# Moving the construction of the gated diagonal matrices in the expert loop from the Vector engine to the Scalar engine

A Trainium2 kernel in raw Bass, reviewed for correctness before it was run.

## The reference

~~~python
import jax, jax.numpy as jnp
from jax import lax
import numpy as np
D_MODEL = 1024
BATCH = 1
SEQ = 1024
DEPTH = 1
CHUNK = 64
N_META = 16
HEAD_DIM = 64
SB_HEADS = 8
SWA_HEADS = 8
SWA_KV_HEADS = 2
SWA_GROUP = SWA_HEADS // SWA_KV_HEADS
SB_WIDTH = SB_HEADS * HEAD_DIM
SWA_WIDTH = SWA_HEADS * HEAD_DIM
SWA_KV_WIDTH = SWA_KV_HEADS * HEAD_DIM
MIX_WIDTH = SB_WIDTH + SWA_WIDTH
IN_WIDTH = 3 * SB_WIDTH + SWA_WIDTH + 2 * SWA_KV_WIDTH
IN_SPLITS = (SB_WIDTH, 2 * SB_WIDTH, 3 * SB_WIDTH, 3 * SB_WIDTH + SWA_WIDTH,
             3 * SB_WIDTH + SWA_WIDTH + SWA_KV_WIDTH)
SB_BLOCK = 128
WINDOW = 128
WINDOW_CHUNKS = WINDOW // CHUNK
ROPE_THETA = 10000.0
PEER_HEADS = 8
PEER_N_KEYS = 128
PEER_N_EXPERTS = PEER_N_KEYS * PEER_N_KEYS
PEER_KEY_DIM = 128
PEER_HALF = PEER_KEY_DIM // 2
PEER_TOPK = 16
PEER_TOKEN_BLOCK = 128
RMS_EPS = 1e-6
kernel_name = 'hybrid_stickbreak_swa_sink_peer_block'
def rmsnorm(x, gain):
    xf = x.astype(jnp.float32)
    y = xf * lax.rsqrt(jnp.mean(xf * xf, axis=-1, keepdims=True) + RMS_EPS)
    return (y * gain.astype(jnp.float32)).astype(x.dtype)
def rope(x, pos):
    half = HEAD_DIM // 2
    inv_freq = ROPE_THETA ** (-jnp.arange(half, dtype=jnp.float32) / half)
    ang = pos.astype(jnp.float32)[:, None] * inv_freq[None, :]
    cos = jnp.cos(ang)[None, :, None, :]
    sin = jnp.sin(ang)[None, :, None, :]
    xf = x.astype(jnp.float32)
    x1, x2 = xf[..., :half], xf[..., half:]
    return jnp.concatenate([x1 * cos - x2 * sin, x2 * cos + x1 * sin], axis=-1).astype(x.dtype)
def stick_breaking_attention(q, k, v):
    L = q.shape[2]
    n_blk = -(-L // SB_BLOCK)
    pad = n_blk * SB_BLOCK - L
    padw = ((0, 0), (0, 0), (0, pad), (0, 0))
    q, k, v = jnp.pad(q, padw), jnp.pad(k, padw), jnp.pad(v, padw)
    scale = HEAD_DIM ** -0.5
    outs = []
    for i in range(n_blk):
        kv_len = (i + 1) * SB_BLOCK
        q_i = q[:, :, i * SB_BLOCK:kv_len]
        k_i, v_i = k[:, :, :kv_len], v[:, :, :kv_len]
        z = jnp.einsum('bhqd,bhkd->bhqk', q_i, k_i).astype(jnp.float32) * scale
        t_idx = i * SB_BLOCK + jnp.arange(SB_BLOCK)
        s_idx = jnp.arange(kv_len)
        mask = s_idx[None, :] < t_idx[:, None]
        log_fail = jnp.where(mask, -jax.nn.softplus(z), 0.0)
        later_fail = lax.cumsum(log_fail, axis=3, reverse=True) - log_fail
        w = jnp.where(mask, jnp.exp(jax.nn.log_sigmoid(z) + later_fail), 0.0)
        outs.append(jnp.einsum('bhqk,bhkd->bhqd', w.astype(v.dtype), v_i))
    return jnp.concatenate(outs, axis=2)[:, :, :L]
def _sink_attend(qx, kx, vx, mask, sink):
    s = jnp.einsum('bcqkgd,bcskd->bckgqs', qx, kx).astype(jnp.float32) * (HEAD_DIM ** -0.5)
    s = jnp.where(mask[None, :, None, None, None, :], s, -jnp.inf)
    sk = jnp.broadcast_to(sink[None, None, :, :, None, None], s.shape[:-1] + (1,))
    p = jax.nn.softmax(jnp.concatenate([s, sk], axis=-1), axis=-1)[..., :-1]
    return jnp.einsum('bckgqs,bcskd->bcqkgd', p.astype(vx.dtype), vx)
def sliding_window_sink_attention(q, k, v, sinks):
    B, L = q.shape[0], q.shape[1]
    n_real = L - N_META
    nc = n_real // CHUNK
    n_prev = WINDOW_CHUNKS - 1
    sink = sinks.astype(jnp.float32).reshape(SWA_KV_HEADS, SWA_GROUP)
    qg = q.reshape(B, L, SWA_KV_HEADS, SWA_GROUP, HEAD_DIM)
    o_meta = _sink_attend(qg[:, None, :N_META], k[:, None, :N_META], v[:, None, :N_META],
                          jnp.ones((1, N_META), dtype=bool), sink)
    o_meta = o_meta.reshape(B, N_META, SWA_WIDTH)
    qr = qg[:, N_META:].reshape(B, nc, CHUNK, SWA_KV_HEADS, SWA_GROUP, HEAD_DIM)
    def band(t):
        tc = t[:, N_META:].reshape(B, nc, CHUNK, SWA_KV_HEADS, HEAD_DIM)
        tp = jnp.pad(tc, ((0, 0), (n_prev, 0), (0, 0), (0, 0), (0, 0)))
        win = jnp.concatenate([tp[:, j:j + nc] for j in range(WINDOW_CHUNKS)], axis=2)
        meta = jnp.broadcast_to(t[:, None, :N_META], (B, nc, N_META, SWA_KV_HEADS, HEAD_DIM))
        return jnp.concatenate([meta, win], axis=2)
    offset = jnp.repeat(jnp.arange(WINDOW_CHUNKS) - n_prev, CHUNK)
    valid = (jnp.arange(nc)[:, None] + offset[None, :]) >= 0
    mask = jnp.concatenate([jnp.ones((nc, N_META), dtype=bool), valid], axis=1)
    o_real = _sink_attend(qr, band(k), band(v), mask, sink).reshape(B, n_real, SWA_WIDTH)
    return jnp.concatenate([o_meta, o_real], axis=1)
def hybrid_mixer(h, ln, w_in, sb_norm, swa_norm, sinks, w_out):
    B, L = h.shape[0], h.shape[1]
    xn = rmsnorm(h, ln)
    proj = xn @ w_in
    qa, ka, va, qb, kb, vb = jnp.split(proj, IN_SPLITS, axis=-1)
    heads_a = lambda t: t.reshape(B, L, SB_HEADS, HEAD_DIM).transpose(0, 2, 1, 3)
    o_a = stick_breaking_attention(heads_a(qa), heads_a(ka), heads_a(va))
    o_a = o_a.transpose(0, 2, 1, 3).reshape(B, L, SB_WIDTH)
    pos = jnp.arange(L)
    qb = rope(qb.reshape(B, L, SWA_HEADS, HEAD_DIM), pos)
    kb = rope(kb.reshape(B, L, SWA_KV_HEADS, HEAD_DIM), pos)
    vb = vb.reshape(B, L, SWA_KV_HEADS, HEAD_DIM)
    o_b = sliding_window_sink_attention(qb, kb, vb, sinks)
    o = jnp.concatenate([rmsnorm(o_a, sb_norm), rmsnorm(o_b, swa_norm)], axis=-1)
    return o @ w_out
def peer_ffn(x, w_query, sub_keys, expert_u, expert_v):
    B, S, D = x.shape
    T = B * S
    n_blk = -(-T // PEER_TOKEN_BLOCK)
    t = jnp.pad(x.reshape(T, D), ((0, n_blk * PEER_TOKEN_BLOCK - T), (0, 0)))
    t = t.reshape(n_blk, PEER_TOKEN_BLOCK, D)
    def block(tb):
        q = (tb @ w_query).reshape(PEER_TOKEN_BLOCK, PEER_HEADS, 2, PEER_HALF)
        s = jnp.einsum('thpd,hpnd->thpn', q, sub_keys)
        s1, i1 = lax.top_k(s[:, :, 0], PEER_TOPK)
        s2, i2 = lax.top_k(s[:, :, 1], PEER_TOPK)
        cand_s = (s1[..., :, None] + s2[..., None, :]).reshape(PEER_TOKEN_BLOCK, PEER_HEADS, PEER_TOPK * PEER_TOPK)
        cand_i = (i1[..., :, None] * PEER_N_KEYS + i2[..., None, :]).reshape(PEER_TOKEN_BLOCK, PEER_HEADS, PEER_TOPK * PEER_TOPK)
        top_s, pos = lax.top_k(cand_s, PEER_TOPK)
        idx = jnp.take_along_axis(cand_i, pos, axis=-1)
        g = jax.nn.softmax(top_s.astype(jnp.float32), axis=-1)
        u = expert_u[idx]
        act = jax.nn.gelu(jnp.einsum('thkd,td->thk', u, tb).astype(jnp.float32), approximate=False)
        coef = (g * act).astype(tb.dtype)
        return jnp.einsum('thk,thkd->td', coef, expert_v[idx])
    out = lax.map(block, t).reshape(n_blk * PEER_TOKEN_BLOCK, D)[:T]
    return out.reshape(B, S, D)
def setup_inputs(seed: int = 0) -> dict:
    key = jax.random.key(seed)
    ks = jax.random.split(key, 16)
    f32 = jnp.float32
    nrm = lambda k, shape, s: jax.random.normal(k, shape, f32) * s
    return {
        'x': nrm(ks[0], (BATCH, SEQ, D_MODEL), 1.0),
        'meta_tokens': nrm(ks[1], (N_META, D_MODEL), 1.0),
        'ln_mix': 1.0 + nrm(ks[2], (DEPTH, D_MODEL), 0.02),
        'w_in': nrm(ks[3], (DEPTH, D_MODEL, IN_WIDTH), D_MODEL ** -0.5),
        'sb_out_norm': 1.0 + nrm(ks[4], (DEPTH, SB_WIDTH), 0.02),
        'swa_out_norm': 1.0 + nrm(ks[5], (DEPTH, SWA_WIDTH), 0.02),
        'sinks': nrm(ks[6], (DEPTH, SWA_HEADS), 0.5),
        'w_out': nrm(ks[7], (DEPTH, MIX_WIDTH, D_MODEL), MIX_WIDTH ** -0.5),
        'ln_ffn': 1.0 + nrm(ks[8], (DEPTH, D_MODEL), 0.02),
        'peer_query': nrm(ks[9], (DEPTH, D_MODEL, PEER_HEADS * PEER_KEY_DIM), D_MODEL ** -0.5),
        'peer_sub_keys': nrm(ks[10], (DEPTH, PEER_HEADS, 2, PEER_N_KEYS, PEER_HALF), PEER_HALF ** -0.5),
        'expert_u': nrm(ks[11], (DEPTH, PEER_N_EXPERTS, D_MODEL), D_MODEL ** -0.5),
        'expert_v': nrm(ks[12], (DEPTH, PEER_N_EXPERTS, D_MODEL), 0.1),
        'final_norm': 1.0 + nrm(ks[13], (D_MODEL,), 0.02),
    }
def reference(x, meta_tokens, ln_mix, w_in, sb_out_norm, swa_out_norm, sinks, w_out,
              ln_ffn, peer_query, peer_sub_keys, expert_u, expert_v, final_norm):
    b = x.shape[0]
    meta = jnp.broadcast_to(meta_tokens.astype(x.dtype)[None], (b, N_META, D_MODEL))
    h = jnp.concatenate([meta, x], axis=1)
    for layer in range(DEPTH):
        h = h + hybrid_mixer(h, ln_mix[layer], w_in[layer], sb_out_norm[layer],
                             swa_out_norm[layer], sinks[layer], w_out[layer])
        if layer == DEPTH - 1:
            h = h[:, N_META:]
        h = h + peer_ffn(rmsnorm(h, ln_ffn[layer]), peer_query[layer], peer_sub_keys[layer],
                         expert_u[layer], expert_v[layer])
    return rmsnorm(h, final_norm)
_drawn_inputs = setup_inputs
def setup_inputs(seed=0):
    import zlib
    import numpy as np
    out = dict(_drawn_inputs(seed))
    spreads = {}
    factors = {'sb_out_norm': 17.387,
     'swa_out_norm': 16.875,
     'sinks': 8.0,
     'ln_ffn': 30.244,
     'final_norm': 7.559}
    for name, (base, spread) in spreads.items():
        noise = np.random.default_rng([zlib.crc32(name.encode()), seed]).standard_normal(out[name].shape)
        drawn = base * np.exp(spread * noise) if base else spread * noise
        out[name] = __import__('jax').numpy.asarray(drawn.astype(out[name].dtype))
    for name, factor in factors.items():
        out[name] = (out[name] * factor).astype(out[name].dtype)
    return out
~~~

## The kernel before

This version passed the check below.

Parts that the change does not touch are left out, as marked.

~~~python
from contextlib import ExitStack
import numpy as np
import concourse.bass as bass
from concourse import mybir
F32 = mybir.dt.float32
U32 = mybir.dt.uint32
ALU = mybir.AluOpType
ACT = mybir.ActivationFunctionType
AX = mybir.AxisListType
P = 128
D = 1024
SEQ = 1024
META = 16
HD = 64
HEADS = 8
PAIRS = HEADS // 2
DC = D // P
NT = SEQ // P
L = SEQ + META
QKW = 3 * P
VW = HEADS * HD + P
CHUNK = 64
WIN = META + 3 * CHUNK
PREV = META + CHUNK
KCOLS = META + CHUNK + SEQ
EPS = 1e-6
QSCALE = HD ** -0.5
NKEYS = 128
NEXP = NKEYS * NKEYS
TOPK = 16
PH = 8
K = PH * TOPK
NEG = -1e30
NB = 8
GRP = 2
NG = K // GRP
SEGS = []
# ... lines 38 to 42 left out
NC = _at
# ... lines 44 to 52 left out
LAST = PAIRS - 1
EARLY, LATE = units_of(0, 512), units_of(512, SEQ)
LAST_TO = 512 + P
LAST_EARLY, LAST_LATE = units_of(0, LAST_TO), units_of(LAST_TO, SEQ)
# ... lines 57 to 59 left out
SPANS = ((0, 512), (512, 512), (SEQ, META))
KEY_BANKS = (2, 3, 6, 7)
AHEAD = 2
ZB = 4
SPB = 4
assert len(EARLY) % 2 == 0
LATE_AT = [34 + 5 * _u // 4 for _u in range(len(LATE))]
NL = len(LATE)
HEAD_AT = (0, 2, 4, 5, 7, 9, 10)
LKB = 6
NLADD = sum(u[0] < NT for u in LATE)
# ... lines 71 to 75 left out
C_IOTA = 6 * P
C_WM = C_IOTA + NC
C_GAIN = C_WM + 2 * WIN
C_LNM = C_GAIN + 8
C_ALL = C_LNM + DC
# ... lines 81 to 92 left out
def block_program(nc, x, meta, w_pair, w_v, w_kb, consts, rope_cs, w_out, sinks, ln_ffn, fnorm,
                  w_query, keys_t, experts, out):
    with ExitStack() as ctx:
        def sb(name, words):
            return ctx.enter_context(nc.sbuf_tensor(name, [P, words], F32))
        def sem(name):
            return ctx.enter_context(nc.semaphore(name))
        def scratch(name, shape):
            return nc.dram_tensor(name, shape, F32, kind="Internal").ap()
# ... lines 102 to 109 left out
        ps = ctx.enter_context(nc.psum_tensor("ps", [P, 8, 512], F32))
# ... lines 111 to 124 left out
        keysT = grid(sb("keysT", PH * NKEYS), PH)
        r_uv = sb("r_uv", NB * 2 * D)
        uv = grid(r_uv[:, :], NB)
        xnT_v, vall_v, xt_v = parts(r_uv, [DC * L, (NT + 1) * VW, 2 * D])
        xnT, vall, xt = grid(xnT_v, DC), grid(vall_v, NT + 1), grid(xt_v, 2)
# ... lines 130 to 145 left out
        (pT_v, ssb_v, sq_v, qT_v, hs, hnn, in_v, topv_v, topi_v, topf_v, cs_v, ci_v,
         lw1_v, tops_v, pos_v, posf_v, idxf, idxn, gn, actv, gel, idxcur, gcur, diag_v) = parts(r_wk, [
             2048, 2048, D, D, D, D, 512 + P + 512, 256, 256, 256, PH * NC, PH * NC,
             512, K, K, K, K, K, K, K, K, K, K, 4 * P])
        pT = pT_v.rearrange("p (a h n) -> p a h n", a=2, h=8)
        s_all = grid(pT_v, 2 * PH)
        ssb = grid(ssb_v[:, 0:HEADS * WIN], HEADS)
        sq = grid(sq_v, 8)
        hnT = grid(sq_v, DC)
        half = TOPK // 2 * NC
        eq_pT, eq_first = (
            [grid(view[:, at:at + half], TOPK // 2) for at in (0, step)]
            for view, step in ((pT_v, PH * NKEYS), (sq_v, half)))
        qT = grid(qT_v, PH)
        ob = grid(qT_v[:, 0:512], 4)
        qb_v, vown, oa_v = parts(in_v, [512, P, 512])
# ... lines 162 to 164 left out
        topi = grid(topi_v.bitcast(U32), 16)
        cs, ci = grid(cs_v, PH), grid(ci_v, PH)
        tops, posf = grid(tops_v, PH), grid(posf_v, PH)
        pos = grid(pos_v.bitcast(U32), PH)
        idxf3, gn3, gcur3 = grid(idxf, PH), grid(gn, PH), grid(gcur, PH)
        idxn_u, idxcur_u = idxn.bitcast(U32), idxcur.bitcast(U32)
        diag = grid(diag_v, 4)
        lq, *lkv = parts(in_v, [512] + [2 * P] * 2)
        lkv += parts(sq_v, [2 * P] * (LKB - 2))
# ... lines 174 to 184 left out
        r4 = small[:, 48:50]
        gsum = small[:, 50:58]
        onecol = small[:, 58:59]
        epscol = small[:, 59:60]
# ... lines 189 to 197 left out
        consts_in, side_in, wv_in, wkb_in = sem("consts_in"), sem("side_in"), sem("wv_in"), sem("wkb_in")
        x_in = [sem("x_in0"), sem("x_in1")]
        squared, scaled, turned, xT_ready = sem("squared"), sem("scaled"), sem("turned"), sem("xT_ready")
        xT_kept, v_summed, v_kept = sem("xT_kept"), sem("v_summed"), sem("v_kept")
        zeroed, k_summed, k_kept, k_turned, k_roped = (
            sem("zeroed"), sem("k_summed"), sem("k_kept"), sem("k_turned"), sem("k_roped"))
        side_out = sem("side_out")
        wpair_in, proj_summed, proj_kept, q_turned, q_roped = (
            sem("wpair_in"), sem("proj_summed"), sem("proj_kept"), sem("q_turned"), sem("q_roped"))
        vpair_ready, qb_out, qb_free, oa_out, oT_free, oT_ready = (
            sem("vpair_ready"), sem("qb_out"), sem("qb_free"), sem("oa_out"), sem("oT_free"),
            sem("oT_ready"))
        z_ready, abs_ready, log_ready, sp_ready, tri_done, acc_ready, w_ready, w_used = (
            sem("z_ready"), sem("abs_ready"), sem("log_ready"), sem("sp_ready"), sem("tri_done"),
            sem("acc_ready"), sem("w_ready"), sem("w_used"))
        eps_set = sem("eps_set")
        lq_in, lkv_in = sem("lq_in"), [sem(f"lkv_in{i}") for i in range(LKB)]
        lz_ready, llog_ready, lsp_ready, ltri_done, lacc_ready, lw_ready, lw_used = (
            sem("lz_ready"), sem("llog_ready"), sem("lsp_ready"), sem("ltri_done"),
            sem("lacc_ready"), sem("lw_ready"), sem("lw_used"))
        lo_ready, lo_out = sem("lo_ready"), sem("lo_out")
        wout_in, wq_in = sem("wout_in"), sem("wq_in")
        wout_scaled = sem("wout_scaled")
        tile_in, score_done, max_ready, exp_ready, p_ready = (
            sem("tile_in"), sem("score_done"), sem("max_ready"), sem("exp_ready"), sem("p_ready"))
        pt_done, pt_kept_a, pt_kept_v, ob_done, ob_ready, ssq_done, r2_ready = (
            sem("pt_done"), sem("pt_kept_a"), sem("pt_kept_v"), sem("ob_done"), sem("ob_ready"),
            sem("ssq_done"), sem("r2_ready"))
        mix_done, h2_ready, h2_squared, hn_ready = (
            sem("mix_done"), sem("h2_ready"), sem("h2_squared"), sem("hn_ready"))
        hnT_done, hnT_kept, qT_done, qT_kept, key_done, key_kept = (
            sem("hnT_done"), sem("hnT_kept"), sem("qT_done"), sem("qT_kept"), sem("key_done"),
            sem("key_kept"))
        oa_in, gate_in, gate_exp, routed = sem("oa_in"), sem("gate_in"), sem("gate_exp"), sem("routed")
        head_ready, head_in, head_exp = sem("head_ready"), sem("head_in"), sem("head_exp")
        rows_in = [sem(f"rows_in{i}") for i in range(NB)]
        idx_ready, dotted, gelu_ready, diag_ready, rows_used = (
            sem("idx_ready"), sem("dotted"), sem("gelu_ready"), sem("diag_ready"), sem("rows_used"))
        h2_copied, h2_free, h3_ready, h3_squared, out_ready, out_done = (
            sem("h2_copied"), sem("h2_free"), sem("h3_ready"), sem("h3_squared"), sem("out_ready"),
            sem("out_done"))
        passed = {}
        for name in ("pe", "act", "dve", "pool", "sp"):
            passed[name] = sem("passed_" + name)
        act_own, dve_own = sem("act_own"), sem("dve_own")
        def gate(eng, name, semaphore, value):
            eng.wait_ge(semaphore, value)
            eng.sem_inc(passed[name], 1)
        N_SIDE = 4
        block = ctx.enter_context(nc.Block())
        @block.sync
        def _(sp_eng):
            e = sp_eng
            e.dma_start(xt[:, 0, :], x[0:P, :]).then_inc(x_in[0], 16)
            e.dma_start(cst[:, :], consts).then_inc(consts_in, 16)
            e.dma_start(xt[:, 1, :], x[P:2 * P, :]).then_inc(x_in[1], 16)
            e.dma_start(wv[:, :, :], w_v).then_inc(wv_in, 16)
            e.dma_start(wkb[:, :, :], w_kb).then_inc(wkb_in, 16)
            e.dma_start(r_wq[:, DC * VW:DC * VW + 2 * L], rope_cs).then_inc(wkb_in, 16)
            e.dma_start(wpair[:, :, :], w_pair[0]).then_inc(wpair_in, 16)
            with nc.sync.Fori(1, NT // 2) as m:
                for u in range(2):
                    e.wait_ge(turned, 2 * m + u - 1)
                    e.dma_start(xt[:, u, :], x[bass.ds((2 * m + u) * P, P), :]).then_inc(x_in[u], 16)
            e.wait_ge(turned, NT - 1)
            e.dma_start(xt[0:META, 0, :], meta).then_inc(x_in[0], 16)
            e.dma_start(sinkb[:, :], sinks.partition_broadcast(P)).then_inc(side_in, 16)
            e.dma_start(lnb[:, :], ln_ffn.partition_broadcast(P)).then_inc(side_in, 16)
            e.dma_start(fnb[:, :], fnorm.partition_broadcast(P)).then_inc(side_in, 16)
            e.dma_start(keysT[:, :, :], keys_t).then_inc(side_in, 16)
            e.wait_ge(zeroed, 1)
            e.dma_start(vb_dram[0:CHUNK, :], oT[0:CHUNK, 0:P]).then_inc(side_out, 16)
            e.dma_start(kb_dram[:, META:META + CHUNK], oT[:, 0:CHUNK]).then_inc(side_out, 16)
            e.wait_ge(v_kept, NT + 1 + AHEAD)
# ... lines 272 to 280 left out
            def pair_moves(hp, more):
# ... lines 282 to 300 left out
                e.wait_ge(oT_ready, hp + 1 + 1)
                n = 512 if more else LAST_TO
                e.dma_start(oa_dram[:, bass.ds(hp, 1), 0:n], oT[:, 0:n].rearrange("p (a n) -> p a n", a=1)
                            ).then_inc(oa_out, 16)
# ... lines 305 to 310 left out
            def load_tile(t):
# ... lines 312 to 316 left out
                e.dma_start(hs[:, :], x[cols, :]).then_inc(tile_in, 16)
                if isinstance(t, int) and t == 0:
                    e.wait_ge(oa_out, 16 * PAIRS)
                e.dma_start(oa[:, :, :], oa_dram[:, :, cols]).then_inc(oa_in, 16)
# ... lines 321 to 325 left out
            def late_moves(b):
# ... lines 327 to 329 left out
                for i in range(NT + 1):
                    j, m = NT - 1 - i, i % LKB
                    if i == 2:
                        gate(e, "sp", qT_done, PH * b + 2 * PH)
                    if i >= LKB:
                        gate(e, "sp", lw_used, NL * b + 2 * (i - LKB + 1))
                    if i < NT:
                        e.dma_start(grid(lkv[m], 1), lkv_dram[:, pair, j:j + 1, :].rearrange("p o j c -> p (o j) c")
                                    ).then_inc(lkv_in[m], 16)
                    else:
                        e.dma_start(grid(lkv[m][:, 0:META], 1), lkm_dram[:, pair, :]).then_inc(lkv_in[m], 16)
                        e.dma_start(grid(lkv[m][0:META, P:2 * P], 1), lvm_dram[:, pair, :]
# ... lines 342 to 364 left out
        def _(pool):
# ... lines 366 to 405 left out
            def gathers_of(b, late=False):
                for k in range(K):
# ... lines 408 to 413 left out
                    g.indirect_dma_start(uv[:, k % NB, :], None, experts,
                                         bass.IndirectOffsetOnAxis(idxcur_u[:, k:k + 1], 0)
                                         ).then_inc(rows_in[k % NB], 16)
                    if late and k % GRP == GRP - 1:
                        for u in late_units(k // GRP - 6):
# ... lines 419 to 426 left out
        def _(act):
# ... lines 428 to 464 left out
            for i, (c0, w) in enumerate(SPANS):
                act.wait_ge(k_summed, i + 1)
                a.activation(ropx[:, c0:c0 + w], ps[:, i, 0:w], ACT.Copy).then_inc(k_kept, 1)
            kept = ([(qpair, c0, w, QSCALE) for c0, w in SPANS[:2]] + [(kpair, c0, w, 1.0) for c0, w in SPANS]
                    + [(ropx, c0, w, QSCALE) for c0, w in SPANS[:2]])
            own.settle()
            log_exp_table()
            def pair(hp, units):
                ub, nu = len(EARLY) * hp, len(units)
                for i, (dst, c0, w, s) in enumerate(kept):
                    if i == 0:
                        gate(act, "act", qb_free, hp + 1)
                    act.wait_ge(proj_summed, 7 * hp + i + 1)
                    a.activation(dst[:, c0:c0 + w], ps[:, 4 + i % 2, 0:w], ACT.Copy, scale=s).then_inc(proj_kept, 1)
                def logs(u):
                    j, t0, w, h = units[u]
                    r = P if j < NT else META
                    act.wait_ge(abs_ready, ub + u + 1)
                    link(a.activation(az[0:r, u % 2, 0:w], az[0:r, u % 2, 0:w], ACT.Exp, scale=-1.0))
                    a.activation(az[0:r, u % 2, 0:w], az[0:r, u % 2, 0:w], ACT.Ln, bias=1.0).then_inc(log_ready, 1)
                def weights(u):
                    j, t0, w, h = units[u]
                    r = P if j < NT else META
                    gate(act, "act", w_used, ub + u + 1)
                    act.wait_ge(tri_done, ub + u + 1)
# ... lines 490 to 499 left out
            def late_logs(b, u):
                j, t0, w, h = late_list(b)[u]
                r = P if j < NT else META
                if u >= 1:
                    gate(act, "act", lsp_ready, NL * b + u)
                act.wait_ge(lz_ready, NL * b + u + 1)
                link(a.activation(laz[0:r, 0:w], ps[0:r, 2 + u % ZB, 0:w], ACT.Abs))
                link(a.activation(laz[0:r, 0:w], laz[0:r, 0:w], ACT.Exp, scale=-1.0))
                a.activation(laz[0:r, 0:w], laz[0:r, 0:w], ACT.Ln, bias=1.0).then_inc(llog_ready, 1)
            def late_weights(b, u):
                j, t0, w, h = late_list(b)[u]
                r = P if j < NT else META
                if u >= 2:
                    gate(act, "act", lw_used, NL * b + u - 1)
                act.wait_ge(ltri_done, NL * b + u + 1)
                a.activation(lw[u % 2][0:r, 0:w], ps[0:r, 2 + u % ZB, 0:w], ACT.Exp).then_inc(lw_ready, 1)
            def tile_step(step, t):
# ... lines 517 to 522 left out
                elif step == "pT":
                    for i in range(2):
                        act.wait_ge(pt_done, 4 * t + i + 1)
                        last = a.activation(pT[0:PREV, 0, 4 * i:4 * i + 4, :],
                                            grid(ps[0:PREV, 2 + i, :], 4), ACT.Copy)
                    last.then_inc(pt_kept_a, 1)
                elif step == "ob":
# ... lines 530 to 532 left out
                    a.activation(sq[:, 4:8, :], grid(ps[:, 6, :], 4), ACT.Square)
                    a.activation(ob[:, :, :], grid(ps[:, 6, :], 4), ACT.Copy).then_inc(ob_ready, 1)
                elif step == "h2sq":
                    act.wait_ge(h2_ready, t + 1)
# ... lines 537 to 540 left out
                    rsqrt_mean(r2, ps[:, 7, 0:2], HEADS * HD).then_inc(r2_ready, 1)
                elif step == "hnT":
                    for i in range(2):
                        act.wait_ge(hnT_done, 2 * t + i + 1)
                        a.activation(hnT[:, 4 * i:4 * i + 4, :], grid(ps[:, 2 + i, :], 4), ACT.Copy
                                     ).then_inc(hnT_kept, 1)
                elif step == "qT":
                    for i in range(2):
                        act.wait_ge(qT_done, PH * t + 4 * i + 4)
                        a.activation(qT[:, 4 * i:4 * i + 4, :], grid(ps[:, 4 + i, :], 4), ACT.Copy
                                     ).then_inc(qT_kept, 1)
                elif step == "keys":
                    for i, bank in enumerate(KEY_BANKS):
                        act.wait_ge(key_done, 4 * t + i + 1)
                        a.activation(s_all[:, 4 * i:4 * i + 4, :], grid(ps[:, bank, :], 4), ACT.Copy
                                     ).then_inc(key_kept, 1)
                elif step == "gexp":
                    act.wait_ge(gate_in, t + 1)
                    a.activation(gn, gn, ACT.Exp).then_inc(gate_exp, 1)
            def head_gates(h):
                act.wait_ge(head_in, h + 1)
                a.activation(gn3[:, h, :], gn3[:, h, :], ACT.Exp).then_inc(head_exp, 1)
            at = {7: "exp", 10: "pT", 13: "ob", 15: "r2", 20: "h2sq", 23: "hnT", 32: "qT", 34: "keys", 58: "gexp"}
            for step in at.values():
                if step == "gexp":
                    head_gates(0)
                else:
                    tile_step(step, 0)
                if step == "ob":
                    act.wait_ge(wout_in, 16)
                    for c in range(2 * PAIRS):
                        last = a.activation(wout[:, c, :], wout[:, c, :], ACT.Copy, scale=mixgain[:, c:c + 1])
                    last.then_inc(wout_scaled, 1)
            def experts_of(b, more, late=False):
                for n in range(NG):
                    act.wait_ge(dotted, K * b + GRP * (n + 1))
                    a.activation(gel[:, GRP * n:GRP * n + GRP], actv[:, GRP * n:GRP * n + GRP], ACT.Gelu
                                 ).then_inc(gelu_ready, 1)
                    if isinstance(b, int) and b == 0 and n - 1 in HEAD_AT:
                        head_gates(1 + HEAD_AT.index(n - 1))
                    if more and n in at:
                        tile_step(at[n], b + 1)
                    if late and (late_units(n - 4) or late_units(n - 2)):
                        log_exp_table()
                        for u in late_units(n - 4):
                            late_weights(b, u)
                        for u in late_units(n - 2):
                            late_logs(b, u)
                act.wait_ge(h3_ready, b + 1 + 1)
                link(a.activation(hncur[:, :], h2cur[:, :], ACT.Square, accum_out=r4[:, 0:1]))
                rsqrt_mean(r4[:, 1:2], r4[:, 0:1], D).then_inc(h3_squared, 1)
            own.settle()
            experts_of(0, True, True)
            own.settle()
            with a.Fori(1, LAST) as b:
                experts_of(b, True, True)
                own.settle()
            experts_of(LAST, True, True)
            own.settle()
            with a.Fori(PAIRS, NT - 1) as b:
                experts_of(b, True)
                own.settle()
            experts_of(NT - 1, False)
        @block.vector
        def _(dve):
            v = nc.vector
            own = Own(dve, dve_own)
            link = own.link
            dve.sem_inc(xT_ready, AHEAD)
            dve.sem_inc(q_roped, AHEAD)
            dve.sem_inc(oT_ready, 1)
            dve.sem_inc(routed, 2)
            dve.sem_inc(idx_ready, 2)
            dve.sem_inc(gate_in, 1)
            dve.sem_inc(h3_ready, 1)
# ... lines 616 to 618 left out
            def polish(r, sums, n):
                rows, w = r.shape
                m, q = (newton[0:rows, w * i:w * i + w] for i in range(2))
                v.tensor_scalar(m, sums, 1.0 / n, EPS, ALU.mult, ALU.add)
                link(v.tensor_tensor(q, r, r, ALU.mult))
                link(v.tensor_tensor(q, q, m, ALU.mult))
                link(v.tensor_scalar(q, q, -0.5, 1.5, ALU.mult, ALU.add))
                link(v.tensor_tensor(r, r, q, ALU.mult))
            def front(n, u, rows):
                dve.wait_ge(squared, n + 1)
                polish(nr[0:rows, u:u + 1], nssq[0:rows, u:u + 1], D)
                v.tensor_scalar(xt[0:rows, u, :], xt[0:rows, u, :], nr[0:rows, u:u + 1], None, ALU.mult
                                ).then_inc(scaled, 1)
            def back(n, u, rows):
# ... lines 633 to 635 left out
                for c in range(0, DC, 4):
                    last = v.tensor_tensor(
                        xTc[:, u, c:c + 4, 0:rows], grid(ps[:, 2 * u + c // 4, :], 4)[:, :, 0:rows],
                        lnmix[:, c:c + 4].unsqueeze(2).to_broadcast([P, 4, rows]), ALU.mult)
                last.then_inc(xT_ready, 1)
            front(0, 0, P)
# ... lines 642 to 653 left out
            def rotate(bank, c0, w):
                cols = slice(c0, c0 + w)
                v.tensor_tensor(ropt[:, cols], ps[:, bank, 0:w], sin[:, cols], ALU.mult)
                link(v.tensor_tensor(ropx[:, cols], ropx[:, cols], cos[:, cols], ALU.mult))
                return v.tensor_tensor(ropx[:, cols], ropx[:, cols], ropt[:, cols], ALU.add)
            for i, (c0, w) in enumerate(SPANS):
# ... lines 660 to 662 left out
            def pair(hp, units):
# ... lines 664 to 667 left out
                def magnitude(u):
                    j, t0, w, h = units[u]
                    r = P if j < NT else META
                    if u >= 2:
                        dve.wait_ge(sp_ready, ub + u - 1)
                    dve.wait_ge(z_ready, ub + u + 1)
                    v.tensor_scalar(az[0:r, u % 2, 0:w].bitcast(U32), ps[0:r, u % ZB, 0:w].bitcast(U32),
                                    0x7FFFFFFF, None, ALU.bitwise_and).then_inc(abs_ready, 1)
                def softplus(u):
                    j, t0, w, h = units[u]
                    r = P if j < NT else META
                    if u >= SPB:
                        dve.wait_ge(acc_ready, ab + min(u - SPB + 1, adds(units)))
# ... lines 681 to 731 left out
            def tile_step(step, t):
                if step == "mask":
                    dve.wait_ge(score_done, t + 1)
                    m = winmask[:, 0 if isinstance(t, int) and t == 0 else 1, :]
                    for i in range(4):
                        last = v.tensor_tensor(ssb[:, 2 * i:2 * i + 2, :], grid(ps[:, 2 + i, 0:2 * WIN], 2),
# ... lines 738 to 741 left out
                    v.tensor_tensor(se, sinkb[:, :], mx, ALU.subtract)
                    v.tensor_scalar(nmx, mx, -1.0, None, ALU.mult).then_inc(max_ready, 1)
                elif step == "norm":
                    dve.wait_ge(exp_ready, t + 1)
                    link(v.tensor_tensor(rden, rs, se, ALU.add))
                    link(v.reciprocal(rden, rden))
                    v.tensor_tensor(ssb[:, :, :], ssb[:, :, :], rden.unsqueeze(2).to_broadcast([P, HEADS, WIN]),
                                    ALU.mult).then_inc(p_ready, 1)
                elif step == "pT":
                    for i in range(2):
# ... lines 752 to 757 left out
                elif step == "h2":
                    dve.wait_ge(mix_done, 4 * t + 4)
                    hg = grid(hs, 2)
                    link(v.scalar_tensor_tensor(out=hg, in0=ps[:, 2:4, :], scalar=r2[:, 0:1], in1=hg,
                                                op0=ALU.mult, op1=ALU.add))
                    v.scalar_tensor_tensor(out=hg, in0=ps[:, 4:6, :], scalar=r2[:, 1:2], in1=hg,
                                           op0=ALU.mult, op1=ALU.add).then_inc(h2_ready, 1)
                elif step == "hn":
                    dve.wait_ge(h2_squared, t + 1)
                    polish(r3[:, 1:2], r3[:, 0:1], D)
                    v.scalar_tensor_tensor(out=hnn, in0=hs, scalar=r3[:, 1:2], in1=lnb[:, :],
                                           op0=ALU.mult, op1=ALU.mult).then_inc(hn_ready, 1)
                elif step[0] == "cands":
                    heads = slice(4 * step[1], 4 * step[1] + 4)
                    second = slice(PH + 4 * step[1], PH + 4 * step[1] + 4)
                    v.tensor_copy(topf[:, second, :], topi[:, second, :])
                    link(v.tensor_copy(topf[:, heads, :], topi[:, heads, :]))
                    link(v.tensor_scalar(topf[:, heads, :], topf[:, heads, :], float(NKEYS), None, ALU.mult))
                    for both, into in ((topv, cs), (topf, ci)):
                        for a0, na, nb, at in SEGS:
# ... lines 778 to 782 left out
                elif step == "gate":
                    v.tensor_tensor(gn3, tops[:, :, :], tops[:, :, 0:1].to_broadcast([P, PH, TOPK]),
                                    ALU.subtract).then_inc(gate_in, 1)
                    link(v.tensor_copy(idxn_u, idxf))
                elif step == "routed":
                    dve.wait_ge(gate_exp, t + 1)
                    link(v.tensor_reduce(gsum, gn3, AX.X, ALU.add))
                    link(v.reciprocal(gsum, gsum))
                    v.tensor_tensor(gn3, gn3, gsum.unsqueeze(2).to_broadcast([P, PH, TOPK]), ALU.mult
                                    ).then_inc(routed, 1)
                    v.tensor_copy(idxcur_u[:, 0:K // 2], idxn_u[:, 0:K // 2]).then_inc(idx_ready, 1)
                elif step[0] == "top":
                    if step[1] == 0:
                        gate(dve, "dve", key_kept, 4 * t + 4)
                    top16(topv, topi, s_all, (step[1], PH + step[1]))
                elif step[0] == "pick":
                    h = step[1]
                    eq = eq_first if isinstance(t, int) and t == 0 else eq_pT
                    top16(tops, pos, cs, (h,))
                    link(v.tensor_copy(posf[:, h, :], pos[:, h, :]))
                    for k in range(TOPK):
                        last = v.scalar_tensor_tensor(out=eq[2 * k // TOPK][:, k % (TOPK // 2), :], in0=iota, scalar=posf[:, h, k:k + 1],
                                                      in1=ci[:, h, :], op0=ALU.is_equal, op1=ALU.mult,
                                                      accum_out=idxf3[:, h, k:k + 1])
                    link(last)
            at = {6: "mask", 8: "norm", 11: "pT", 16: "r2", 19: "h2", 21: "hn", 40: ("cands", 0),
                  49: ("cands", 1), 57: "gate", 59: "routed"}
            for h in range(4):
                at.update({36 + h: ("top", h), 41 + 2 * h: ("pick", h), 42 + 2 * h: ("top", 4 + h),
                           50 + 2 * h: ("pick", 4 + h)})
            def head_experts(h):
                tile_step(("pick", h), 0)
                v.tensor_copy(idxcur_u[:, TOPK * h:TOPK * h + TOPK], idxf3[:, h, :]).then_inc(head_ready, 1)
                v.tensor_tensor(gn3[:, h, :], tops[:, h, :], tops[:, h, 0:1].to_broadcast([P, TOPK]),
                                ALU.subtract).then_inc(head_in, 1)
            def head_gates(h):
                dve.wait_ge(head_exp, h + 1)
                link(v.tensor_reduce(gsum[:, h:h + 1], gn3[:, h, :], AX.X, ALU.add))
                link(v.reciprocal(gsum[:, h:h + 1], gsum[:, h:h + 1]))
                link(v.tensor_scalar(gcur3[:, h, :], gn3[:, h, :], gsum[:, h:h + 1], None, ALU.mult))
            for n in sorted(at):
                if at[n] == ("pick", 0):
                    head_experts(0)
                elif at[n][0] != "pick" and at[n] not in ("gate", "routed"):
                    tile_step(at[n], 0)
            link(v.tensor_copy(hncur[:, :], hnn))
            head_gates(0)
            def experts_of(b, more, late=False):
                first = isinstance(b, int) and b == 0
                if not first:
                    v.tensor_copy(idxcur_u[:, K // 2:K], idxn_u[:, K // 2:K]).then_inc(idx_ready, 1)
                    v.tensor_copy(hncur[:, :], hnn)
                    dve.wait_ge(routed, b + 1 + 1)
                    link(v.tensor_copy(gcur, gn))
                for n in range(NG + 1):
                    if n < NG:
                        for k in range(GRP * n, GRP * n + GRP):
                            dve.wait_ge(rows_in[k % NB], (16 * K // NB) * b + 16 * (k // NB + 1))
                            v.tensor_tensor_reduce(uv[:, k % NB, 0:D], uv[:, k % NB, 0:D], hncur[:, :], 1.0, 0.0,
                                                   ALU.mult, ALU.add, actv[:, k:k + 1]).then_inc(dotted, 1)
                    if n == 2:
                        dve.wait_ge(h2_free, b + 1)
                        v.tensor_copy(h2cur[:, :], hs).then_inc(h2_copied, 1)
                    if n > 0:
                        m = n - 1
                        dve.wait_ge(rows_used, K * b + GRP * m + GRP - 4 + NB)
                        dve.wait_ge(gelu_ready, NG * b + m + 1)
                        for k in range(GRP * m, GRP * m + GRP):
                            v.tensor_scalar(diag[:, k % 4, :], ident, gel[:, k:k + 1], gcur[:, k:k + 1],
                                            ALU.mult, ALU.mult).then_inc(diag_ready, 1)
                    if late:
                        for u in late_units(n - 3):
                            late_softplus(b, u)
                        if n == LATE_AT[-1] + 6:
                            dve.wait_ge(lw_used, NL * b + NL)
                            c = late_list(b)[-1][1] - 512
                            v.tensor_copy(laz[:, c:512], ps[:, 6, c:512]).then_inc(lo_ready, 1)
                    if first and n in HEAD_AT:
                        head_experts(1 + HEAD_AT.index(n))
                    if first and n - 2 in HEAD_AT:
                        head_gates(1 + HEAD_AT.index(n - 2))
                    if more and n in at:
                        tile_step(at[n], b + 1)
                dve.wait_ge(rows_used, K * b + K + NB)
                hg = h2cur[:, :].rearrange("p (a n) -> p a n", a=2)
                v.tensor_tensor(hg, ps[:, 0:2, :], hg, ALU.add).then_inc(h3_ready, 1)
                dve.wait_ge(h3_squared, b + 1)
                polish(r4[:, 1:2], r4[:, 0:1], D)
                v.scalar_tensor_tensor(out=h2cur[:, :], in0=h2cur[:, :], scalar=r4[:, 1:2], in1=fnb[:, :],
                                       op0=ALU.mult, op1=ALU.mult).then_inc(out_ready, 1)
            own.settle()
            experts_of(0, True, True)
            own.settle()
            with v.Fori(1, LAST) as b:
                experts_of(b, True, True)
                own.settle()
            experts_of(LAST, True, True)
            own.settle()
            with v.Fori(PAIRS, NT - 1) as b:
                experts_of(b, True)
                own.settle()
            experts_of(NT - 1, False)
        @block.tensor
        def _(pe):
            t_ = nc.tensor
            pe.sem_inc(v_summed, AHEAD)
            pe.sem_inc(w_used, AHEAD)
            pe.sem_inc(rows_used, NB)
            pe.wait_ge(consts_in, 16)
            def front(n, u, rows):
                pe.wait_ge(xT_ready, n + 1)
                pe.wait_ge(scaled, n + 1)
                for c in range(DC):
                    last = t_.transpose(ps[:, 2 * u + c // 4, P * (c % 4):P * (c % 4) + rows],
                                        xt[0:rows, u, P * c:P * c + P], ident[0:rows, 0:rows])
                last.then_inc(turned, 1)
            def back(n, u, rows):
# ... lines 900 to 932 left out
            def pair(hp, units):
# ... lines 934 to 948 left out
                def scores(u):
                    j, t0, w, h = units[u]
                    r = P if j < NT else META
                    rows = slice(HD * h, HD * h + HD)
                    gate(pe, "pe", w_ready, ub + (u + 1 if u >= ZB else ZB))
                    t_.matmul(ps[0:r, u % ZB, 0:w], kpair[rows, P * j:P * j + r], qpair[rows, t0:t0 + w],
                              start=True, stop=False, skip_group_check=True).then_inc(z_ready, 1)
                def later(u):
                    j, t0, w, h = units[u]
                    r = P if j < NT else META
                    own = P if t0 == P * j else 0
                    last_add = max([p for p in range(min(u, adds(units))) if units[p][3] == h
                                    and units[p][1] < t0 + w and t0 < units[p][1] + units[p][2]] + [-1])
# ... lines 962 to 1106 left out
            def experts_of(b, more, late=False):
                for n in range(NG):
                    for k in range(GRP * n, GRP * n + GRP):
                        if k == 0:
                            pe.wait_ge(h3_ready, b + 1)
                        pe.wait_ge(diag_ready, K * b + k + 1)
                        for i in range(2):
                            last = t_.matmul(ps[:, i, :], diag[:, k % 4, :],
                                             uv[:, k % NB, D + 512 * i:D + 512 * i + 512], start=k == 0,
                                             stop=k == K - 1)
                        last.then_inc(rows_used, 1)
                    if more and n in at:
                        tile_step(at[n], b + 1)
# ... lines 1120 to 1149 left out
def rope_table():
# ... lines 1151 to 1154 left out
    angle = (position[None, :] * np.tile(freq, P // half)[:, None]).astype(f)
    sign = np.where(np.arange(P) % HD < half, f(-1), f(1))[:, None]
    return np.concatenate([np.cos(angle), sign * np.sin(angle)], axis=1).astype(f)
def kernel(x, meta_tokens, ln_mix, w_in, sb_out_norm, swa_out_norm, sinks, w_out, ln_ffn, peer_query,
# ... lines 1159 to 1186 left out
    for name, array in given:
        arrays["in_" + name] = np.ascontiguousarray(array)
        args.append(nc.dram_tensor("in_" + name, array.shape, F32, kind="ExternalInput").ap())
    out = nc.dram_tensor("result", (SEQ, D), F32, kind="ExternalOutput").ap()
# ... lines 1191 to 1194 left out
~~~

## The change

In the expert loop the Vector engine computes the 128 dot products per token tile and also builds the diagonal stationary operands `diag` that the Tensor engine uses to accumulate expert rows. The change hands that second job to the Scalar engine. After the Gelu it multiplies `gel` by the gate weights `gcur` and scales `ident` by the result, straight into `diag`. The `gelu_ready` semaphore gives way to `gates_ready`, by which the Vector engine announces that gate weights are in place, and the Vector engine waits on `diag_ready` before it replaces `gcur` for the next tile.

~~~diff
--- before.py
+++ after.py
@@ -230,10 +230,11 @@
             sem("key_kept"))
         oa_in, gate_in, gate_exp, routed = sem("oa_in"), sem("gate_in"), sem("gate_exp"), sem("routed")
         head_ready, head_in, head_exp = sem("head_ready"), sem("head_in"), sem("head_exp")
         rows_in = [sem(f"rows_in{i}") for i in range(NB)]
-        idx_ready, dotted, gelu_ready, diag_ready, rows_used = (
-            sem("idx_ready"), sem("dotted"), sem("gelu_ready"), sem("diag_ready"), sem("rows_used"))
+        idx_ready, dotted, diag_ready, rows_used = (
+            sem("idx_ready"), sem("dotted"), sem("diag_ready"), sem("rows_used"))
+        gates_ready = sem("gates_ready")
         h2_copied, h2_free, h3_ready, h3_squared, out_ready, out_done = (
             sem("h2_copied"), sem("h2_free"), sem("h3_ready"), sem("h3_squared"), sem("out_ready"),
             sem("out_done"))
         passed = {}
@@ -573,10 +574,19 @@
                     last.then_inc(wout_scaled, 1)
             def experts_of(b, more, late=False):
                 for n in range(NG):
                     act.wait_ge(dotted, K * b + GRP * (n + 1))
-                    a.activation(gel[:, GRP * n:GRP * n + GRP], actv[:, GRP * n:GRP * n + GRP], ACT.Gelu
-                                 ).then_inc(gelu_ready, 1)
+                    link(a.activation(gel[:, GRP * n:GRP * n + GRP], actv[:, GRP * n:GRP * n + GRP], ACT.Gelu))
+                    if isinstance(b, int) and b == 0:
+                        act.wait_ge(gates_ready, GRP * n // TOPK + 1)
+                    else:
+                        act.wait_ge(gates_ready, b + PH)
+                    for k in range(GRP * n, GRP * n + GRP):
+                        last = a.activation(gel[:, k:k + 1], gel[:, k:k + 1], ACT.Copy, scale=gcur[:, k:k + 1])
+                    link(last)
+                    act.wait_ge(rows_used, K * b + GRP * n + GRP - 4 + NB)
+                    for k in range(GRP * n, GRP * n + GRP):
+                        a.activation(diag[:, k % 4, :], ident, ACT.Copy, scale=gel[:, k:k + 1]).then_inc(diag_ready, 1)
                     if isinstance(b, int) and b == 0 and n - 1 in HEAD_AT:
                         head_gates(1 + HEAD_AT.index(n - 1))
                     if more and n in at:
                         tile_step(at[n], b + 1)
@@ -818,9 +828,10 @@
             def head_gates(h):
                 dve.wait_ge(head_exp, h + 1)
                 link(v.tensor_reduce(gsum[:, h:h + 1], gn3[:, h, :], AX.X, ALU.add))
                 link(v.reciprocal(gsum[:, h:h + 1], gsum[:, h:h + 1]))
-                link(v.tensor_scalar(gcur3[:, h, :], gn3[:, h, :], gsum[:, h:h + 1], None, ALU.mult))
+                v.tensor_scalar(gcur3[:, h, :], gn3[:, h, :], gsum[:, h:h + 1], None, ALU.mult
+                                ).then_inc(gates_ready, 1)
             for n in sorted(at):
                 if at[n] == ("pick", 0):
                     head_experts(0)
                 elif at[n][0] != "pick" and at[n] not in ("gate", "routed"):
@@ -832,9 +843,10 @@
                 if not first:
                     v.tensor_copy(idxcur_u[:, K // 2:K], idxn_u[:, K // 2:K]).then_inc(idx_ready, 1)
                     v.tensor_copy(hncur[:, :], hnn)
                     dve.wait_ge(routed, b + 1 + 1)
-                    link(v.tensor_copy(gcur, gn))
+                    dve.wait_ge(diag_ready, K * b)
+                    v.tensor_copy(gcur, gn).then_inc(gates_ready, 1)
                 for n in range(NG + 1):
                     if n < NG:
                         for k in range(GRP * n, GRP * n + GRP):
                             dve.wait_ge(rows_in[k % NB], (16 * K // NB) * b + 16 * (k // NB + 1))
@@ -842,15 +854,8 @@
                                                    ALU.mult, ALU.add, actv[:, k:k + 1]).then_inc(dotted, 1)
                     if n == 2:
                         dve.wait_ge(h2_free, b + 1)
                         v.tensor_copy(h2cur[:, :], hs).then_inc(h2_copied, 1)
-                    if n > 0:
-                        m = n - 1
-                        dve.wait_ge(rows_used, K * b + GRP * m + GRP - 4 + NB)
-                        dve.wait_ge(gelu_ready, NG * b + m + 1)
-                        for k in range(GRP * m, GRP * m + GRP):
-                            v.tensor_scalar(diag[:, k % 4, :], ident, gel[:, k:k + 1], gcur[:, k:k + 1],
-                                            ALU.mult, ALU.mult).then_inc(diag_ready, 1)
                     if late:
                         for u in late_units(n - 3):
                             late_softplus(b, u)
                         if n == LATE_AT[-1] + 6:
~~~

## The check

The check is the build for the chip, then a run in the instruction-level simulator with its race detector on. The run must end, and the outputs must be finite and agree with the reference within bounds. The ways it can end:

A. it passes
B. a data race: two accesses to the same memory (SBUF, PSUM or DRAM) that nothing orders, a PSUM bank conflict among them
C. a semaphore race: a wait that different increments can meet, or an increment or clear that is not ordered with a wait and can change what the wait sees
D. deadlock or hang: instructions wait on each other for ever, whether the build finds the cycle, the simulator stops, or the run times out
E. NaN or inf turns up in an output or on the way
F. wrong values: finite, but they differ from the reference by more than the check allows
G. a read of memory that was never written or still holds another tile's data, or an access out of bounds
H. the build refuses the kernel: no space, an operand or instruction that the hardware rules do not allow, or a check of the builder such as low-precision accumulation
I. the chip stops the program with an error

## The review, before the run

**`diag`.** The Scalar engine is now the only writer, and the Tensor engine reads. There are four slots, and group n overwrites those of k−4. The wait `rows_used >= K*b + GRP*n + GRP - 4 + NB` gives 6 at b=0, n=0 against 8 preset, and 12 at n=3, which means groups 0 and 1 are consumed. This is right.

**`gel`, `actv`.** Gelu, in-place scaling and the diagonal write are separated by `link(...)` and `link(last)`. The next tile's dots overwrite `actv` only after `rows_used >= K*b + K + NB`, which implies that every Gelu ran. Safe.

**`gates_ready`.**
- Only the Vector engine increments it: eight times from `head_gates(0..7)`, then once per tile.
- Tile 0 waits for `2n//16 + 1`. Head 1 is needed at n=8 and published at n=2. Head 7 is needed at n=56 and published at n=12.
- Tile b waits for b+8, and tile 1 makes the count 9. The counts match.

**`gcur`.** Tile 0 writes head columns disjoint from those being read. Later tiles wait `diag_ready >= K*b` before the copy, so all scaling reads are over. Safe.

**Deadlock.** The Scalar engine at group n now needs the Tensor engine past group n−2. That closes a cycle only if a Tensor step at position n−3 or earlier waits for the Scalar step at n. The visible Scalar and Vector positions (exp 7, norm 8, pT 10/11, hnT 23, keys 34) suggest consumers follow producers. The Tensor table is not shown, so some risk remains. `head_gates` order holds: the Scalar step at n=1 precedes the Vector wait at n=2.

**Operands.** `ACT.Copy` with a `[P,1]` scale is already used on `wout`. `ident` lies in the constants, which are loaded long before. The product is the same up to rounding.

**`hncur`, the least trusted place.** For b ≥ 1 the Vector engine runs:
- `v.tensor_copy(hncur[:, :], hnn)`, with no increment;
- waits on `routed` and `diag_ready`;
- `v.tensor_copy(gcur, gn).then_inc(gates_ready, 1)`;
- a wait on `rows_in[0]`, then `tensor_tensor_reduce(..., hncur[:, :], ...)`.

Before the change the third step was `link(v.tensor_copy(gcur, gn))`. By the in-order convention this code uses elsewhere, that link also covered the preceding `hncur` copy. `rotate` and `polish` do the same, with one link standing for the unlinked instruction before it. The new line increments a semaphore that only the Scalar engine waits on.

No remaining wait can stand in for it:
- `routed >= b+2` was met by the previous tile's step.
- `diag_ready >= K*b` concerns the previous tile's diagonals.
- `rows_in[0]` belongs to a gather on first-half indices, published in the previous tile's "routed" step before this `hncur` copy.

So the first dot of tile 1 reads `hncur` with no semaphore between it and the same-engine write. The Trainium skill's VectorE page says the pipeline drain does not make a same-engine read-after-write safe; it also reports that one intervening Vector op removed the stale read on silicon. The `gcur` copy is such an op, so values may come out right, but that is not a semaphore order.

The kernel treats such pairs as hazards throughout. Tile 0 uses `link(v.tensor_copy(hncur[:, :], hnn))`. The Vector engine waits on its own `routed`. `pick` gives its throwaway outputs sixteen separate slots. A detector that demands this discipline should report `hncur`.

**`head_gates` without its link.** No Vector instruction reads `gcur`, and the later rewrite of `gsum` follows many links. Safe.

A 8%, B 80%, C 3%, D 5%, E 0.5%, F 2%, G 0.5%, H 1%, I 0%.

Forecast: B

## The result

The version failed with a data race.

~~~text
RaceCondition: Single-core race (core 0)
READ(hncur) without proper synchronization with prior op WRITE(hncur) which is DVE instruction #1222, but this READ is only synchronized with DVE instructions through #1219.
Prior Instruction I-10843 : DVE TensorCopy out=[dt.float32@hncur_set:[[1024, 128], [1, 1024]]] in=[dt.float32@r_wk_set+7168:[[13216, 128], [1, 1024]]] 
Current Instruction I-10856 : DVE TENSOR_TENSOR_REDUCE wait:S[rows_in0]>=R[DVE_tmp_10853] out=[dt.float32@r_uv_set:[[16384, 128], [1, 1024]], dt.float32@r_wk_set+12192:[[13216, 128], [1, 1]]] in=[dt.float32@r_uv_set:[[16384, 128], [1, 1024]], dt.float32@hncur_set:[[1024, 128], [1, 1024]], 0, 1] isa_opcode=174 verify=True op_name=TENSOR_TENSOR_REDUCE rd1_en=True subdim=0 shape=CustomDveShape.TTSS imm2=0.0 row=1 perf_max=0 stateful=False 
~~~

## The repair

A later version passed the same check. Against the failing version:

~~~diff
--- before.py
+++ after.py
@@ -836,19 +836,19 @@
                     head_experts(0)
                 elif at[n][0] != "pick" and at[n] not in ("gate", "routed"):
                     tile_step(at[n], 0)
             link(v.tensor_copy(hncur[:, :], hnn))
             head_gates(0)
             def experts_of(b, more, late=False):
                 first = isinstance(b, int) and b == 0
                 if not first:
                     v.tensor_copy(idxcur_u[:, K // 2:K], idxn_u[:, K // 2:K]).then_inc(idx_ready, 1)
-                    v.tensor_copy(hncur[:, :], hnn)
+                    link(v.tensor_copy(hncur[:, :], hnn))
                     dve.wait_ge(routed, b + 1 + 1)
                     dve.wait_ge(diag_ready, K * b)
                     v.tensor_copy(gcur, gn).then_inc(gates_ready, 1)
                 for n in range(NG + 1):
                     if n < NG:
                         for k in range(GRP * n, GRP * n + GRP):
                             dve.wait_ge(rows_in[k % NB], (16 * K // NB) * b + 16 * (k // NB + 1))
                             v.tensor_tensor_reduce(uv[:, k % NB, 0:D], uv[:, k % NB, 0:D], hncur[:, :], 1.0, 0.0,
                                                    ALU.mult, ALU.add, actv[:, k:k + 1]).then_inc(dotted, 1)
~~~

## Why

The fault is a lost self-synchronisation on the Vector engine at the start of every tile after the first.

Before the change, that opening wrote `v.tensor_copy(hncur[:, :], hnn)` with no increment of its own. Two lines later came `link(v.tensor_copy(gcur, gn))`. The link made the Vector engine wait for its own work up to and including the `gcur` copy, so it also covered the earlier `hncur` copy. The body of `Own` is left out, but the version with this line passed, and `polish` and `rotate` rely on one link in the same way.

The change moved the reading of `gcur` to the Scalar engine and replaced the link with `v.tensor_copy(gcur, gn).then_inc(gates_ready, 1)`. That serves `gcur`, because the Scalar engine waits on `gates_ready`. No Vector instruction waits on it, so the cover for `hncur` went with the link.

The message names this pair:

- The writer is a copy from `r_wk_set+7168`. The parts of `r_wk` before `hnn` are two of 2048 words and three of 1024 words, `hs` being the last of them, which gives 7168. So the source is `hnn`.
- The reader is the `tensor_tensor_reduce` with `rows_in0`. Counting back from the row length 13216, `diag` takes 512 words and `gcur`, `idxcur`, `gel` and `actv` take 128 each, so `actv` starts at 12192. The output is at `r_wk_set+12192`, which is column 0. The reader is therefore the dot product for k = 0.
- The wait value is a register, so the instruction stands in a `Fori` body rather than in the tiles written with plain integers. The message does not say which loop or trip.

Between write and read, the Vector engine passes three waits. `routed` was incremented by the previous tile's "routed" step, `diag_ready >= K*b` is about earlier tiles' diagonals, and `rows_in[0]` follows a gather that does not depend on this `hncur` copy. All three can be satisfied while the copy, instruction #1222, is unfinished. The `own.settle()` at the tile boundary precedes the copy and cannot cover it. Hence the read is ordered only through #1219.

The repair changes one line: `link(v.tensor_copy(hncur[:, :], hnn))`. The Vector engine now waits for the copy to complete before it goes on to the dot products. This restores a real order; it does not merely silence the detector. The `gcur` copy stays unlinked: the Vector engine no longer reads `gcur`, and it waits on `diag_ready` before it rewrites it.

The rest of the change is not at fault. The Scalar engine's building of `diag`, the `gates_ready` counts, the `diag_ready >= K*b` wait and the unlinked `head_gates` are identical in the repaired version, which passes.

The evidence does not settle whether the values in the failing version would have been right.

## On a chip

Harm on a chip is possible in principle but doubtful here. The Trainium skill's VectorE page says that the pipeline drain does not make a same-engine read-after-write safe, yet in its measurements one intervening Vector instruction removed the stale read, and the `gcur` copy stands between this write and this read. No chip run is shown, so the missing order is certain and wrong data is not.

## The review in hindsight

The review forecast B and named the pair the tool reported: the `hncur` copy and the first dot product of a later tile. The deciding step was to ask what the removed link had covered besides its own operand: "that link also covered the preceding `hncur` copy". It then closed off each remaining wait in turn, `routed`, `diag_ready` and `rows_in[0]`, by saying which earlier event satisfies it.

It also kept apart two questions that are easily merged: whether the values might come out right because of the intervening copy, and whether a semaphore orders the pair. Its judgements that `diag`, `gates_ready`, `gcur` and the unlinked `head_gates` are safe agree with the repaired version, which leaves them as they were and passes.

It did not mention `own.settle()` at the tile boundary. That call precedes the copy, so the omission does not alter the argument.

## What to carry to other kernels

When a change removes a wait or turns a self-synchronised instruction into one that signals another engine, list everything the old wait covered, including earlier unsynchronised instructions on the same engine. For each write that loses its cover, find the next reader and the next writer of that memory, and check every wait between them for one that cannot be met before this write has completed. A same-engine read-after-write needs such an order too: the Trainium skill's VectorE page says that the pipeline drain does not give it.
